# A change to a kernel

A Trainium2 kernel in Tile for eight cores. Each change is traced through the code before it is run; then its result is given, and at the end why.

## The inputs

From the reference program:

~~~python
D_MODEL = 1024
BATCH = 1
SEQ = 256
DEPTH = 2
GRID_W = 64
CTX_LEN = 256
N_MIXERS = 3
MOD_CHUNKS = 6
NORM_EPS = 1e-6
SGU_CHUNK = 128
SGU_WIDTH = 2 * D_MODEL
SGU_GROUPS = 8
SGU_GROUP_DIM = SGU_WIDTH // SGU_GROUPS
POOL_WINDOWS = (2, 4, 8, 16)
POOL_WIDTH = D_MODEL
POOL_GROUPS = len(POOL_WINDOWS)
POOL_GROUP_DIM = POOL_WIDTH // POOL_GROUPS
HEAD_DIM = 128
N_Q_HEADS = D_MODEL // HEAD_DIM
N_KV_HEADS = 2
Q_PER_KV = N_Q_HEADS // N_KV_HEADS
AXIS_DIM = HEAD_DIM // 2
ROPE_THETA = 10000.0
ATTN_BLOCK = 128
PEER_HEADS = 8
PEER_KEYS = 128
PEER_EXPERTS = PEER_KEYS * PEER_KEYS
PEER_TOPK = 16
PEER_QDIM = 256
PEER_HALF = PEER_QDIM // 2
PEER_CHUNK = 128
kernel_name = 'hybrid_diffusion_sgu_pool_gqa_peer'
_drawn_inputs = setup_float32
def setup_float32(seed: int = 0) -> dict:
    key = jax.random.key(0)
    ks = iter(jax.random.split(key, 32))
    def nrm(shape, scale):
        return jax.random.normal(next(ks), shape, jnp.float32) * scale
    d = D_MODEL
    n_sgu = len(range(0, DEPTH, N_MIXERS))
    n_pool = len(range(1, DEPTH, N_MIXERS))
    n_attn = len(range(2, DEPTH, N_MIXERS))
    qkv_w = (N_Q_HEADS + 2 * N_KV_HEADS) * HEAD_DIM
    return {
        'x': nrm((BATCH, SEQ, d), 1.0),
        'c': nrm((BATCH, d), 1.0),
        'ctx': nrm((BATCH, CTX_LEN, d), 1.0),
        'c_ctx': nrm((d,), 1.0),
        'ada_w': nrm((DEPTH, d, MOD_CHUNKS * d), 0.5 * d ** -0.5),
        'ada_b': nrm((DEPTH, MOD_CHUNKS * d), 0.02),
        'norm1_g': 1.0 + nrm((DEPTH, d), 0.05),
        'norm2_g': 1.0 + nrm((DEPTH, d), 0.05),
        'sgu_w_in': nrm((n_sgu, d, 2 * SGU_WIDTH), d ** -0.5),
        'sgu_v_gain': 1.0 + nrm((n_sgu, SGU_WIDTH), 0.05),
        'sgu_w_s': nrm((n_sgu, SGU_GROUPS, SGU_CHUNK, SGU_CHUNK), SGU_CHUNK ** -0.5),
        'sgu_b_s': 1.0 + nrm((n_sgu, SGU_GROUPS, SGU_CHUNK), 0.05),
        'sgu_w_out': nrm((n_sgu, SGU_WIDTH, d), SGU_WIDTH ** -0.5),
        'pool_w_in': nrm((n_pool, d, POOL_WIDTH), d ** -0.5),
        'pool_w_grp': nrm((n_pool, POOL_GROUPS, POOL_GROUP_DIM, POOL_GROUP_DIM), POOL_GROUP_DIM ** -0.5),
        'pool_scale': 1.0 + nrm((n_pool, POOL_WIDTH), 0.05),
        'pool_w_out': nrm((n_pool, POOL_WIDTH, d), POOL_WIDTH ** -0.5),
        'attn_w_qkv': nrm((n_attn, d, qkv_w), d ** -0.5),
        'attn_q_gain': 1.0 + nrm((n_attn, HEAD_DIM), 0.05),
        'attn_k_gain': 1.0 + nrm((n_attn, HEAD_DIM), 0.05),
        'attn_w_o': nrm((n_attn, N_Q_HEADS * HEAD_DIM, d), (N_Q_HEADS * HEAD_DIM) ** -0.5),
        'peer_w_q': nrm((DEPTH, d, PEER_HEADS * PEER_QDIM), d ** -0.5),
        'peer_k1': nrm((DEPTH, PEER_HEADS, PEER_KEYS, PEER_HALF), PEER_HALF ** -0.5),
        'peer_k2': nrm((DEPTH, PEER_HEADS, PEER_KEYS, PEER_HALF), PEER_HALF ** -0.5),
        'peer_u': nrm((DEPTH, PEER_EXPERTS, d), d ** -0.5),
        'peer_v': nrm((DEPTH, PEER_EXPERTS, d), PEER_HEADS ** -0.5),
        'final_gain': 1.0 + nrm((d,), 0.05),
    }
def setup_float32(seed=0):
    import zlib
    import numpy as np
    out = dict(_drawn_inputs(seed))
    spreads = {}
    factors = {'norm2_g': 2.966, 'sgu_v_gain': 4.01, 'sgu_b_s': 4.168, 'pool_scale': 4.04}
    for name, (base, spread) in spreads.items():
        noise = np.random.default_rng([zlib.crc32(name.encode()), seed]).standard_normal(out[name].shape)
        drawn = base * np.exp(spread * noise) if base else spread * noise
        out[name] = __import__('jax').numpy.asarray(drawn.astype(out[name].dtype))
    for name, factor in factors.items():
        out[name] = (out[name] * factor).astype(out[name].dtype)
    return out
def setup_inputs():
    return {k: jnp.asarray(v).astype(jnp.bfloat16) for k, v in setup_float32(0).items()}
~~~

## The kernel

This version passes the check below. Lines that stand in the diff are not repeated here, as marked.

~~~python
import numpy as np
import ml_dtypes
from concourse import mybir, bass
from concourse.kernels.custom_comms.mesh import (
    tile_mesh_allgather_device,
    tile_mesh_alltoall_device,
    tile_mesh_reducescatter_device,
)
A = mybir.AluOpType
F = mybir.ActivationFunctionType
BF = mybir.dt.bfloat16
F32 = mybir.dt.float32
I32 = mybir.dt.int32
RG = [list(range(8))]
EPS = 1e-6
AX = ("core_a", "core_b", "hbm")
def input_shard_spec():
    return {
        "c": (None, AX),
        "ada_w": (None, AX, None),
        "sgu_v_gain": (None, AX),
        "sgu_w_s": (None, AX, None, None),
        "sgu_b_s": (None, AX, None),
        "peer_w_q": (None, None, AX),
        "peer_k1": (None, AX, None, None),
        "peer_k2": (None, AX, None, None),
        "peer_u": (None, AX, None),
        "peer_v": (None, AX, None),
    }
def pool_matrices():
    t = np.arange(256)
    out = np.zeros((128, 2, 8, 256), np.float32)
    for g, w in enumerate((2, 4, 8, 16)):
        lo = np.clip(t - w // 2, 0, 256)
        hi = np.clip(t + w // 2, 0, 256)
        B = np.zeros((256, 256), np.float32)
        for a in range(256):
            B[a, lo[a]:hi[a]] = 1.0 / (hi[a] - lo[a])
            B[a, a] -= 1.0
        out[:, :, 2 * g:2 * g + 2, :] = B.T.reshape(2, 128, 256).transpose(1, 0, 2)[:, :, None, :]
    return out.astype(ml_dtypes.bfloat16)
def kernel(tc, ins, outs):
    nc = tc.nc
    V, S, G, T = nc.vector, nc.scalar, nc.gpsimd, nc.tensor
    dma = nc.sync.dma_start
    ET = mybir.EngineType
# ... lines 47 to 53 stand in the diff
        tc.sbuf_pool(name="w", bufs=1) as wp,
        tc.psum_pool(name="ps", bufs=2) as pp,
        tc.manual_schedule(engines={ET.PE, ET.DVE, ET.Activation, ET.SP, ET.Pool}),
# ... lines 57 to 64 stand in the diff
        ada0 = wp.tile([128, 48, 128], BF, name="ada0", tag="ada")
        S.dma_start(ada0[:, 0:16], ada_src[0][:, 0:2048].rearrange("p (j c) -> p j c", c=128))
        ident = cp.tile([128, 128], BF, name="ident")
        dma(ident[:], ident_d[:])
        x_tok = wp.tile([128, 2, 1024], BF, name="x_tok", tag="tmp4", bufs=3)
# ... lines 70 to 99 stand in the diff
        dma(x_o[:], xsrc[:, :, bass.ds(psp * 128, 128)])
        w_out = wp.tile([128, 16, 128], BF, name="w_out", tag="Gall0")
# ... lines 102 to 109 stand in the diff
        V.memset(euler[:], float(np.e))
        iotaX = cp.tile([128, 128, 16], BF, name="iotaX")
        G.iota(iotaX[:], [[1, 128], [0, 16]], base=0, channel_multiplier=0, allow_small_or_imprecise_dtypes=True)
        iota_i = cp.tile([128, 128], I32, name="iota_i")
# ... lines 114 to 121 stand in the diff
            chain.append(i)
        evac = [S.copy]
        def pump(gen, n, *engines):
            for q in range(n):
                evac[0] = engines[q % len(engines)]
                if next(gen, None) is None:
                    return
        CV, CS = V.tensor_copy, S.copy
        sc_ps = bank("m", [128, 1], BF)
        T.transpose(sc_ps[:], row_c[:], ident[0:1, 0:1])
        sc = cp.tile([128, 1], BF, name="sc")
        S.activation(sc[:], sc_ps[:], F.Silu)
        def mod_part(ada, js, name):
            n = len(js)
            ps = bank("m", [128, 8, n])
            for jj, j in enumerate(js):
                for k in range(8):
                    T.matmul(ps[:, k, jj:jj + 1], ada[:, 8 * j + k], sc[:], start=True, stop=True)
# ... lines 140 to 146 stand in the diff
                ns = []
                for (kind, o, i), sem in zip(parts, cc.sems):
                    kw = dict(repeat="R p f -> S p R f") if kind == "g" else dict(rearrange="R P S F -> S P R F")
                    ns.append(cc.remote_dma_broadcast_einops(o, i, remote_sem=sem, **kw))
                for (_, o, _), sem, n in zip(parts, cc.sems, ns):
                    cc.wait_inc(sem, n, acquire=[o])
# ... lines 153 to 161 stand in the diff
        ss = cp.tile([128, 2], F32, name="ss_x")
        junk = wp.tile([128, 2, 1024], BF, name="junk", tag="tmp4", bufs=3)
# ... lines 164 to 186 stand in the diff
        V.tensor_tensor(s1[:], m01[:, :, 0], vec1[:, 0:8], A.add)
# ... lines 188 to 199 stand in the diff
            kk = wp.tile([128, 2, 128], BF, name="kk", tag="kk", bufs=2)
            prefetch(kk[:, 0], ins["peer_k1"][l, 0])
            prefetch(kk[:, 1], ins["peer_k2"][l, 0])
            yield 1
            kps = bank("X", [128, 2, 128], BF)
            for j in range(2):
                T.transpose(kps[:, j], kk[:, j], ident[:])
            kT = wp.tile([128, 2, 128], BF, name="kT", tag="kT", bufs=2)
            evac[0](kT[:], kps[:])
            yield 1
            wqT = wp.tile([128, 2, 8, 128], BF, name="wqT", tag="Gall1")
            for j in range(2):
                ps = bank("X", [128, 8, 128], BF)
                for k in range(8):
                    T.transpose(ps[:, k], wq[:, k, j * 128:(j + 1) * 128], ident[:])
                evac[0](wqT[:, j], ps[:])
                yield 1
            for k2 in range(4):
                ps = bank("X", [128, 2, 2, 128])
                for kk_ in range(2):
                    for j in range(2):
# ... lines 221 to 253 stand in the diff
        for t in range(2):
            v_ps = bank("F", [128, 256])
            for k in range(8):
                T.matmul(v_ps[:], h[:, k, t * 128:(t + 1) * 128], w_in[:, k, 256:512], start=k == 0, stop=k == 7)
            S.activation(v_sb[:, t], v_ps[:], F.Gelu)
            V.tensor_tensor_reduce(vj[:, t], v_sb[:, t], v_sb[:, t], 1.0, 0.0, A.mult, A.add, accum_out=ssv[:, t:t + 1])
        part0 = mod_part(ada0, (2, 3, 4, 5), "l0")
        ssA = cp.tile([128, 8, 2], F32, name="ssA")
        land0 = cp.tile([128, 8, 4], F32, name="mland0")
        exchange(("g", ssA[:], ssv[:]), ("t", land0[:], part0[:]))
        r2_ps = bank("m", [128, NR2], BF)
        T.transpose(r2_ps[:], rows2[:], ident[0:NR2, 0:NR2])
        vec = cp.tile([128, NR2], F32, name="vec")
        V.tensor_copy(vec[:], r2_ps[:])
        xo_ps = bank("m", [128, 2, 128], BF)
        for t in range(2):
            T.transpose(xo_ps[:, t], x_o[:, t], ident[:])
        xown = wp.tile([128, 256], F32, name="xown", tag="xown", bufs=2)
        V.tensor_copy(xown[:], xo_ps[:].rearrange("p t c -> p (t c)"))
        for i in range(2):
            u_ps = bank("A", [128, 256])
            for k in range(8):
                T.matmul(u_ps[:], w_in[:, k, i * 128:(i + 1) * 128], h[:, k, :], start=k == 0, stop=k == 7)
            S.activation(uT[:, i], u_ps[:], F.Gelu)
        def stat_total(stA, name):
            t = cp.tile([128, 2], F32, name="sst_" + name)
            V.tensor_reduce(t[:], stA[:].rearrange("p r t -> p t r"), mybir.AxisListType.X, A.add)
            return t
        def own_mods(l, land, n):
            o = cp.tile([128, n], F32, name=f"own{l}")
            V.tensor_reduce(o[:], land[:].rearrange("p r j -> p j r"), mybir.AxisListType.X, A.add)
            b = 10 + 6 * l + 6 - n
            V.tensor_tensor(o[:], o[:], vec[:, b:b + n], A.add)
# ... lines 287 to 292 stand in the diff
        prodA = wp.tile([128, 2, 8, 256], BF, name="prodA", tag="s8b")
        for i in range(2):
            sv_ps = bank("F", [128, 2, 128])
            for t in range(2):
                T.matmul(sv_ps[:, t], v_sb[:, t, i * 128:(i + 1) * 128], wsR[:, t], start=True, stop=True)
            V.scalar_tensor_tensor(svb[:, i].rearrange("p (n t) -> p n t", n=2), sv_ps[:], vec[:, i:i + 1],
                                   bs_bc[:].unsqueeze(1).broadcast_to([128, 2, 128]), A.mult, A.add)
            V.tensor_tensor(prod[:, i], svb[:, i], uT[:, i], A.mult)
        exchange(*(("g", prodA[:, i], prod[:, i]) for i in range(2)))
        o0 = own_mods(0, land0, 4)
        def gain_own(scale, g, name):
            t = cp.tile([128, 1], F32, name=name)
# ... lines 305 to 314 stand in the diff
            xnew = wp.tile([128, 256], F32, name="xown", tag="xown", bufs=2)
            V.scalar_tensor_tensor(xnew[:], ps, gate, xold[:], A.mult, A.add)
            return xnew
        def partial_stats(xnew, name):
            sq = wp.tile([128, 256], BF, name="sqo", tag="sqo", bufs=2)
            S.activation(sq[:], xnew[:], F.Square)
            sps = bank("m", [128, 2])
            for t in range(2):
                T.matmul(sps[:, t:t + 1], sq[:, t * 128:(t + 1) * 128], ones[:, 0:1], start=True, stop=True)
            st = cp.tile([128, 2], F32, name="st_" + name)
            V.tensor_copy(st[:], sps[:])
            return st
        def gather_x(xnew, aown, name, extra=()):
            xb = wp.tile([128, 256], BF, name="xb", tag="xb", bufs=2)
            V.tensor_scalar(xb[:], xnew[:], aown, None, A.mult)
            st = partial_stats(xnew, name)
            xA = wp.tile([128, 8, 256], BF, name="xA", tag="xA")
            stA = cp.tile([128, 8, 2], F32, name="stA_" + name)
            exchange(("g", xA[:], xb[:]), ("g", stA[:], st[:]), *extra)
            return xA, stA
        def shift_row(sb, w, n, name):
            ps = bank("X", [128, n])
            for k in range(8):
                T.matmul(ps[:], sb[:, k], w[:, k], start=k == 0, stop=k == 7)
            c = wp.tile([128, n], F32, name=name)
            V.tensor_copy(c[:], ps[:])
            return c
        def spread(shift, name):
            sb = wp.tile([128, 8, 128], BF, name="sb_" + name, tag="sb")
            V.tensor_copy(sb[:], shift.unsqueeze(2).broadcast_to([128, 8, 128]))
            return sb
        def route(t, s_ps, rs, crow, mid=lambda: None):
            s_sb = wp.tile([128, 2, 128], F32, name="s_sb", tag="s_sb", bufs=2)
            V.scalar_tensor_tensor(s_sb[:].rearrange("p j n -> p (j n)"), s_ps[:], rs[:, t:t + 1], crow[:], A.mult, A.add)
            comp = wp.tile([128, 2, 128], I32, name="comp", tag="comp", bufs=2)
            V.scalar_tensor_tensor(comp[:], s_sb[:].bitcast(I32), -128,
                                   iota_i[:].unsqueeze(1).broadcast_to([128, 2, 128]), A.bitwise_and, A.bitwise_or)
            mid()
            top = wp.tile([128, 2, 16], F32, name="top", tag="top", bufs=2)
            mr = wp.tile([128, 2, 128], F32, name="mr", tag="mr", bufs=2)
            src = [comp[:, q].bitcast(F32) for q in range(2)]
            for q in range(2):
                V.max(top[:, q, 0:8], src[q])
            for q in range(2):
                V.match_replace(mr[:, q], top[:, q, 0:8], src[q], -3.0e38)
            for q in range(2):
                V.max(top[:, q, 8:16], mr[:, q])
            ti = top[:].bitcast(I32)
            idx = wp.tile([128, 2, 16], I32, name="idx", tag="idx", bufs=2)
            V.tensor_scalar(idx[:, 0], ti[:, 0], 127, 7, A.bitwise_and, A.logical_shift_left)
            val = wp.tile([128, 2, 16], I32, name="val", tag="val", bufs=2)
            V.tensor_scalar(val[:], ti, -128, None, A.bitwise_and)
            V.tensor_scalar(idx[:, 1], ti[:, 1], 127, None, A.bitwise_and)
            vf = val[:].bitcast(F32)
            NC = 100
            cand = wp.tile([128, NC], F32, name="cand", tag="cand", bufs=2)
            cidx = wp.tile([128, NC], I32, name="cidx", tag="cidx", bufs=2)
            for dstt, srct, op in ((cand, vf, A.add), (cidx, idx, A.bitwise_or)):
                for a0, na, nb, off in ((0, 4, 16, 0), (4, 12, 3, 64)):
                    V.tensor_tensor(dstt[:, off:off + na * nb].rearrange("p (a b) -> p a b", a=na),
                                    srct[:, 0, a0:a0 + na].unsqueeze(2).broadcast_to([128, na, nb]),
                                    srct[:, 1, 0:nb].unsqueeze(1).broadcast_to([128, na, nb]), op)
            comp2 = wp.tile([128, NC], I32, name="comp2", tag="comp2", bufs=2)
            V.scalar_tensor_tensor(comp2[:], cand[:].bitcast(I32), -16384, cidx[:], A.bitwise_and, A.bitwise_or)
            best = wp.tile([128, 16], F32, name="best", tag="best", bufs=2)
            mr2 = wp.tile([128, NC], F32, name="mr2", tag="mr2", bufs=2)
            src = comp2[:].bitcast(F32)
            V.max(best[:, 0:8], src)
            V.match_replace(mr2[:], best[:, 0:8], src, -3.0e38)
            V.max(best[:, 8:16], mr2[:])
            bi = best[:].bitcast(I32)
            pi = wp.tile([128, 3, 16], I32, name="pi", tag="pi", bufs=2)
            V.tensor_scalar(pi[:, 2], bi, -16384, None, A.bitwise_and)
# ... lines 388 to 405 stand in the diff
        def gate_sum(lt):
            z_ps = bank("m", [128, 16])
            T.matmul(z_ps[:], blk16[:], lt[:, 2], start=True, stop=True)
            return z_ps
        def gate_norm(lt, z_ps):
# ... lines 411 to 422 stand in the diff
            V.tensor_scalar(dg[:, 0], ident[:], rs[:, 0:1], None, A.mult)
            S.activation(dg[:, 1], ident[:], F.Copy, scale=rs[:, 1:2])
            r_ps = bank("m", [128, 256])
            T.matmul(r_ps[:], ones[:], dg[:].rearrange("p t c -> p (t c)"), start=True, stop=True)
            rsb = wp.tile([128, 256], BF, name="rsb", tag="rsb")
            S.copy(rsb[:], r_ps[:])
            fill("h")
            h = wp.tile([128, 8, 256], BF, name="h", tag="h")
# ... lines 431 to 439 stand in the diff
            OH1 = wp.tile([128, 2, 128, 16], BF, name="OH1", tag="OH1")
            Gs = wp.tile([128, 2, 128, 16], BF, name="Gs", tag="gs8")
            fs = wp.tile([128, 2, 8, 128], BF, name="fs", tag="tmp4", bufs=3)
            frs = wp.tile([128, 2, 128], BF, name="fr", tag="fr", bufs=2)
            a_ps = [None]
            def a_unit(i):
                if i % 2 == 0:
# ... lines 447 to 453 stand in the diff
            def onehots(t, lt, z):
                b3 = lambda c: lt[:, c].unsqueeze(1).broadcast_to([128, 128, 16])
                V.tensor_tensor(OH2[:, t], iotaX[:], b3(1), A.is_equal)
                V.tensor_tensor(OH1[:, t], iotaX[:], b3(0), A.is_equal)
                gate_norm(lt, z)
                V.tensor_tensor(OH1[:, t], OH1[:, t], b3(2), A.mult)
            def dense_gates(t):
                for b in range(4):
                    ps = bank("X", [128, 4, 128])
                    for j in range(4):
                        T.matmul(ps[:, j], OH2[:, t, :, 4 * b + j], OH1[:, t, :, 4 * b + j], start=True, stop=True)
                    S.copy(Gs[:, t, :, 4 * b:4 * b + 4], ps[:].rearrange("p j i -> p i j"))
                Gall = wp.tile([128, 8, 16, 16], BF, name=f"Gall{t}", tag=f"Gall{t}")
                tile_mesh_alltoall_device(tc, Gall[:].rearrange("p r i a -> p r (i a)"),
                                          Gs[:, t].rearrange("p (s i) j -> p s (i j)", s=8), replica_groups=RG)
                return Gall
            def weighted(t, i, Gall):
                nat = gA[:, i, t * 128:(t + 1) * 128].rearrange("p (r a) -> p r a", r=8)
# ... lines 472 to 492 stand in the diff
            pv = [bank("F", [128, 4, 128]) for _ in range(2)]
            for i in range(16):
                weighted(0, i, Gall0)
                for k in range(8):
                    T.matmul(pv[k // 4][:, k % 4], VT[:, i, k * 128:(k + 1) * 128], gA[:, i, 0:128], start=i == 0 and k % 4 == 0, stop=i == 15 and k % 4 == 3)
            fill("pv")
            CS(fs[:, 0, 0:4], pv[0][:])
            CV(fs[:, 0, 4:8], pv[1][:])
# ... lines 501 to 506 stand in the diff
                    k = 4 * k4 + j
                    for i in range(16):
                        T.matmul(ps[:, j], VT[:, i, k * 128:(k + 1) * 128], gA[:, i, 128:256], start=i == 0, stop=i == 15)
                if k4 == 0:
                    CS(fs[:, 1, 0:4], ps[:])
                else:
                    CS(fs[:, 1, 4:6], ps[:, 0:2])
                    CV(fs[:, 1, 6:8], ps[:, 2:4])
            tile_mesh_reducescatter_device(tc, frs[:, 1], fs[:, 1], "R p S f -> S p f", replica_groups=RG)
            fill("rs")
            return residual(frs[:].rearrange("p t c -> p (t c)"), gate, xown)
        pT = wp.tile([128, 8, 128], BF, name="pT")
        pwi = wp.tile([128, 8, 128], BF, name="pwi")
        bt = wp.tile([128, 2, 256], BF, name="bt")
# ... lines 521 to 534 stand in the diff
                    for dj in range(2):
                        for ci in range(2):
                            T.transpose(ps[:, g, dj, ci * 128:(ci + 1) * 128], wg[:, 2 * g2 + g, ci, dj * 128:(dj + 1) * 128], ident[:])
                evac[0](wgT[:, 2 * g2:2 * g2 + 2], ps[:])
                yield 1
            for g2 in range(2):
                ps = bank("X", [128, 4, 128])
                for g in range(2):
                    for ci in range(2):
                        for dj in range(2):
                            gg = 2 * g2 + g
                            T.matmul(ps[:, 2 * g + ci], wgT[:, gg, dj, ci * 128:(ci + 1) * 128], pwo[:, 2 * gg + dj], start=dj == 0, stop=dj == 1)
                evac[0](pT[:, 4 * g2:4 * g2 + 4], ps[:])
                yield 1
        def share(src, n, name):
            t = cp.tile([128, 8, n], F32, name=name)
# ... lines 551 to 576 stand in the diff
                state["o1"] = o1 = own_mods(1, land, 6)
                sh = cp.tile([128, 2], F32, name="sh_own")
                V.tensor_copy(sh[:, 0:1], o1[:, 0:1])
                V.tensor_copy(sh[:, 1:2], o1[:, 3:4])
# ... lines 581 to 596 stand in the diff
        for t in range(2):
            ps = bank("F", [128, 128])
            for k in range(8):
                T.matmul(ps[:], xA[:, k, t * 128:(t + 1) * 128], pwi[:, k], start=k == 0, stop=k == 7)
            V.scalar_tensor_tensor(z[:, t], ps[:], rs[:, t:t + 1], state["crowz"][:], A.mult, A.add)
        zp_ps = bank("F", [128, 256])
        for t in range(2):
            T.matmul(zp_ps[:], z[:, t], bt[:, t], start=t == 0, stop=t == 1)
        zp = wp.tile([128, 256], BF, name="zp")
# ... lines 606 to 625 stand in the diff
        for t in range(2):
            T.transpose(ps[:, t], xb[:, t * 128:(t + 1) * 128], ident[:])
        xbt = wp.tile([128, 256], BF, name="xbt", tag="xb", bufs=2)
        V.tensor_copy(xbt[:], ps[:].rearrange("p t c -> p (t c)"))
        st = partial_stats(xown, "f")
        xtA = wp.tile([128, 8, 256], BF, name="xtA", tag="h")
        stA = cp.tile([128, 8, 2], F32, name="stA_f")
        with tc.collective(replica_groups=RG, shared_outs=[xtA[:], stA[:]], sems=2) as cc:
            r0, r1 = cc.sems
            n1 = cc.remote_dma_broadcast_einops(stA[:], st[:], remote_sem=r1, repeat="R p f -> S p R f")
            n0 = cc.remote_dma_broadcast_einops(xtA[:], xbt[:], remote_sem=r0, repeat="R p f -> S p R f")
            cc.wait_inc(r1, n1, acquire=[stA[:]])
            cc.wait_inc(r0, n0, acquire=[xtA[:]])
        rsf = rstd_small(stat_total(stA, "f")[:], 1024, "f")
        xt4 = xtA[:].rearrange("p r (t c) -> p r t c", t=2)
        ot = wp.tile([128, 2, 8, 128], BF, name="ot", tag="tmp4", bufs=3)
        for t in range(2):
            V.tensor_scalar(ot[:, t], xt4[:, :, t], rsf[:, t:t + 1], None, A.mult)
            (dma if t else S.dma_start)(outs[0][0].rearrange("(t p) d -> p t d", p=128)[:, t], ot[:, t].rearrange("p r c -> p (r c)"))
~~~

## The check

Each version is built for the chip and then run in the instruction-level simulator with its race detector on. The run must end, and the outputs must be finite and agree with the reference within bounds. A version can fail by a data race, a semaphore race, a deadlock, NaN or inf, wrong values, a read of memory that it has not written, or a refusal by the build. The simulator fills memory that was never written with NaN and refuses most reads of bytes that still belong to an earlier tile. Tile gives a tile its slot at its first write; tiles of one tag take their slots in the order in which the code first writes them, while other ready work may be reordered; a deadlock over slots is found when the kernel is built.

## Change 1, to the kernel above

~~~diff
--- before.py
+++ after.py
@@ -47,7 +47,6 @@
     ident_d = nc.inline_tensor(np.eye(128, dtype=np.float32).astype(ml_dtypes.bfloat16), name="ident_c")
     blk = np.kron(np.eye(8), np.ones((16, 16))).astype(np.float32)
     blk_d = nc.inline_tensor(blk.astype(ml_dtypes.bfloat16), name="blk_c")
-    eye16_d = nc.inline_tensor(np.eye(16, dtype=np.float32), name="eye16_c")
     bt_d = nc.inline_tensor(pool_matrices(), name="bt_c")
     with (
         tc.sbuf_pool(name="c", bufs=1) as cp,
@@ -57,8 +56,6 @@
     ):
         def bank(tag, shape, dt=F32):
             return pp.tile(shape, dt, name="bank_" + tag, tag=tag, bufs=2)
-        psp = nc.sync.partition_id()
-        pac = S.partition_id()
         row_c = cp.tile([1, 128], BF, name="row_c")
         dma(row_c[:], ins["c"][:])
         ada_src = [ins["ada_w"][l] for l in range(2)]
@@ -70,30 +67,32 @@
         xsrc = ins["x"][0].rearrange("(t p) d -> p t d", p=128)
         dma(x_tok[:, 0], xsrc[:, 0])
         dma(x_tok[:, 1], xsrc[:, 1])
-        rr = lambda ap: ap.rearrange("(r p) -> r p", p=128)
-        rows1 = cp.tile([24, 128], BF, name="rows1")
-        S.dma_start(rows1[0:16], rr(ins["ada_b"][0, 0:2048]))
-        S.dma_start(rows1[16:24], rr(ins["norm1_g"][0]))
         ones = cp.tile([128, 128], BF, name="ones")
         V.memset(ones[:], 1.0)
         warm = cp.tile([128, 1], F32, name="warm")
         S.activation(warm[:], ones[:, 0:1], F.Silu)
+        psp = nc.sync.partition_id()
+        pgp = G.partition_id()
         w_in = wp.tile([128, 8, 512], BF, name="w_in", tag="s8a")
         wsrc = ins["sgu_w_in"][0].rearrange("(k p) c -> p k c", p=128)
         dma(w_in[:, :, 256:512], wsrc[:, :, bass.ds(psp * 256 + 2048, 256)])
         dma(w_in[:, :, 0:256], wsrc[:, :, bass.ds(psp * 256, 256)])
+        rr = lambda ap: ap.rearrange("(r p) -> r p", p=128)
+        rows1 = cp.tile([24, 128], BF, name="rows1")
+        G.dma_start(rows1[0:16], rr(ins["ada_b"][0, 0:2048]))
+        G.dma_start(rows1[16:24], rr(ins["norm1_g"][0]))
+        ws_raw = wp.tile([128, 128], BF, name="ws_raw")
+        dma(ws_raw[:], ins["sgu_w_s"][0, 0])
         dma(ada0[:, 16:48], ada_src[0][:, 2048:6144].rearrange("p (j c) -> p j c", c=128))
         NR2 = 27
         rows2 = cp.tile([NR2, 128], BF, name="rows2")
         def load_rows2():
-            S.dma_start(rows2[0:2], rr(ins["sgu_v_gain"][0]))
-            S.dma_start(rows2[2:10], rr(ins["pool_scale"][0]))
-            S.dma_start(rows2[10:22], ins["ada_b"].rearrange("l (j c) -> (l j) c", c=1024)[:, bass.ds(pac * 128, 128)])
-            S.dma_start(rows2[22:24], ins["norm1_g"][:, bass.ds(pac * 128, 128)])
-            S.dma_start(rows2[24:26], ins["norm2_g"][:, bass.ds(pac * 128, 128)])
-            S.dma_start(rows2[26:27], ins["final_gain"][:].unsqueeze(0)[:, bass.ds(pac * 128, 128)])
-        ws_raw = wp.tile([128, 128], BF, name="ws_raw")
-        dma(ws_raw[:], ins["sgu_w_s"][0, 0])
+            G.dma_start(rows2[0:2], rr(ins["sgu_v_gain"][0]))
+            G.dma_start(rows2[2:10], rr(ins["pool_scale"][0]))
+            G.dma_start(rows2[10:22], ins["ada_b"].rearrange("l (j c) -> (l j) c", c=1024)[:, bass.ds(pgp * 128, 128)])
+            G.dma_start(rows2[22:24], ins["norm1_g"][:, bass.ds(pgp * 128, 128)])
+            G.dma_start(rows2[24:26], ins["norm2_g"][:, bass.ds(pgp * 128, 128)])
+            G.dma_start(rows2[26:27], ins["final_gain"][:].unsqueeze(0)[:, bass.ds(pgp * 128, 128)])
         bs_bc = cp.tile([128, 128], BF, name="bs_bc")
         dma(bs_bc[:], ins["sgu_b_s"][0, 0].partition_broadcast(128))
         x_o = wp.tile([128, 2, 128], BF, name="x_o")
@@ -102,8 +101,6 @@
         dma(w_out[:], ins["sgu_w_out"][0].rearrange("(k p) c -> p k c", p=128)[:, :, bass.ds(psp * 128, 128)])
         blk16 = cp.tile([128, 128], BF, name="blk16")
         dma(blk16[:], blk_d[:])
-        eye16 = cp.tile([16, 16], F32, name="eye16")
-        dma(eye16[:], eye16_d[:])
         mhalf = cp.tile([128, 2], F32, name="mhalf")
         V.memset(mhalf[:], -0.5)
         euler = cp.tile([128, 16], F32, name="euler")
@@ -114,8 +111,13 @@
         G.iota(iota_i[:], [[1, 128]], base=0, channel_multiplier=0)
         DEPTH = 3
         chain = []
-        def prefetch(dst, src):
+        def sync_after(i, other):
+            tc.add_manual_dep(i.ins, other.ins.name,
+                              mybir.DependencyInfo(mybir.DependencyClass.Sync, mybir.DependencyReason.DATA), reason="prefetch gate")
+        def prefetch(dst, src, gate=None):
             i = dma(dst, src)
+            if gate is not None:
+                sync_after(i, gate)
             if len(chain) >= DEPTH:
                 tc.add_manual_dep(i.ins, chain[-DEPTH].ins.name,
                                   mybir.DependencyInfo(mybir.DependencyClass.Sync, mybir.DependencyReason.DATA), reason="prefetch depth")
@@ -140,7 +142,6 @@
             part = cp.tile([128, 8, n], F32, name="part_" + name)
             V.tensor_copy(part[:], ps[:])
             return part
-        load_rows2()
         def exchange(*parts):
             outs_ = [o for _, o, _ in parts]
             with tc.collective(replica_groups=RG, shared_outs=outs_, sems=len(parts)) as cc:
@@ -153,9 +154,10 @@
         p01 = mod_part(ada0, (0, 1), "m01")
         all01 = cp.tile([128, 8, 16], F32, name="all01")
         exchange(("g", all01[:], p01[:].rearrange("p k j -> p (k j)")))
+        last_ms = [None]
         def rstd_small(ss, n, name):
             ms = cp.tile([128, 2], F32, name="ms", tag="ms", bufs=2)
-            V.tensor_scalar(ms[:], ss, 1.0 / n, EPS, A.mult, A.add)
+            last_ms[0] = V.tensor_scalar(ms[:], ss, 1.0 / n, EPS, A.mult, A.add)
             rs = cp.tile([128, 2], F32, name="rs_" + name)
             G.tensor_tensor(rs[:], ms[:], mhalf[:], A.pow)
             return rs
@@ -164,23 +166,14 @@
         S.activation(junk[:, 1], x_tok[:, 1], F.Square, accum_out=ss[:, 1:2])
         V.tensor_tensor_reduce(junk[:, 0], x_tok[:, 0], x_tok[:, 0], 1.0, 0.0, A.mult, A.add, accum_out=ss[:, 0:1])
         rs = rstd_small(ss[:], 1024, "x")
+        load_rows2()
         xn = wp.tile([128, 2, 1024], BF, name="xn", tag="tmp4", bufs=3)
         for t in range(2):
             V.tensor_scalar(xn[:, t], x_tok[:, t], rs[:, t:t + 1], None, A.mult)
-        xnT = wp.tile([128, 8, 256], BF, name="xnT", tag="tmp4", bufs=3)
-        for t in range(2):
-            ps = bank("X", [128, 8, 128], BF)
-            for k in range(8):
-                T.transpose(ps[:, k], xn[:, t, k * 128:(k + 1) * 128], ident[:])
-            (CV if t else CS)(xnT[:, :, t * 128:(t + 1) * 128], ps[:])
         r1_ps = bank("m", [128, 24], BF)
         T.transpose(r1_ps[:], rows1[:], ident[0:24, 0:24])
         vec1 = cp.tile([128, 24], F32, name="vec1")
         V.tensor_copy(vec1[:], r1_ps[:])
-        wsT_ps = bank("m", [128, 128], BF)
-        T.transpose(wsT_ps[:], ws_raw[:], ident[:])
-        wsT = cp.tile([128, 128], BF, name="wsT")
-        V.tensor_copy(wsT[:], wsT_ps[:])
         m01 = cp.tile([128, 8, 2], F32, name="m01")
         V.tensor_reduce(m01[:].rearrange("p k j -> p (k j)"), all01[:].rearrange("p r f -> p f r"), mybir.AxisListType.X, A.add)
         s1 = cp.tile([128, 8], F32, name="s1")
@@ -188,12 +181,22 @@
         a1 = cp.tile([128, 8], F32, name="a1")
         V.tensor_tensor(a1[:], m01[:, :, 1], vec1[:, 8:16], A.add)
         V.scalar_tensor_tensor(a1[:], a1[:], 1.0, vec1[:, 16:24], A.add, A.mult)
+        xnT = wp.tile([128, 8, 256], BF, name="xnT", tag="tmp4", bufs=3)
+        for t in range(2):
+            ps = bank("X", [128, 8, 128], BF)
+            for k in range(8):
+                T.transpose(ps[:, k], xn[:, t, k * 128:(k + 1) * 128], ident[:])
+            (CV if t else CS)(xnT[:, :, t * 128:(t + 1) * 128], ps[:])
         h = wp.tile([128, 8, 256], BF, name="h", tag="h")
         for k in range(8):
             if k % 4 == 3:
                 S.activation(h[:, k], xnT[:, k], F.Identity, bias=s1[:, k:k + 1], scale=a1[:, k:k + 1])
             else:
                 V.tensor_scalar(h[:, k], xnT[:, k], a1[:, k:k + 1], s1[:, k:k + 1], A.mult, A.add)
+        wsT_ps = bank("m", [128, 128], BF)
+        T.transpose(wsT_ps[:], ws_raw[:], ident[:])
+        wsT = cp.tile([128, 128], BF, name="wsT")
+        V.tensor_copy(wsT[:], wsT_ps[:])
         def peer_fold(l, wk):
             wq = wp.tile([128, 8, 256], BF, name="wq", tag="stg", bufs=5)
             prefetch(wq[:], ins["peer_w_q"][l].rearrange("(k p) c -> p k c", p=128))
@@ -221,33 +224,37 @@
                         T.matmul(ps[:, kk_, j], wqT[:, j, 2 * k2 + kk_], kT[:, j], start=True, stop=True)
                 evac[0](wk[:, 2 * k2:2 * k2 + 2], ps[:].rearrange("p a b c -> p a (b c)"))
                 yield 1
-        def load_u(l, UT):
+        VT = wp.tile([128, 16, 1024], BF, name="VT", tag="VT")
+        UTs = []
+        def load_u(l, gate=None):
             usrc = ins["peer_u"][l].rearrange("(i p) d -> p i d", p=128)
             raws = []
-            for b in range(8):
-                raw = wp.tile([128, 2, 1024], BF, name="uraw", tag="stg", bufs=5)
-                for j in range(2):
-                    prefetch(raw[:, j], usrc[:, 2 * b + j])
+            for i in range(16):
+                if l == 0 or i >= 8:
+                    raw = VT[:, i]
+                else:
+                    if i % 2 == 0:
+                        st = wp.tile([128, 2, 1024], BF, name="uraw", tag="stg", bufs=5)
+                    raw = st[:, i % 2]
+                prefetch(raw, usrc[:, i], gate if i < 3 else None)
                 raws.append(raw)
+                if l and i == 7:
+                    yield 1
             yield 1
-            for b in range(8):
-                raw = raws[b]
-                for j in range(2):
-                    ps = bank("X", [128, 8, 128], BF)
-                    for k in range(8):
-                        T.transpose(ps[:, k], raw[:, j, k * 128:(k + 1) * 128], ident[:])
-                    evac[0](UT[:, 2 * b + j], ps[:])
-                    yield 1
-        def load_v(l):
-            VT = wp.tile([128, 16, 1024], BF, name="VT", tag="VT")
+            for i in range(16):
+                ps = bank("X", [128, 8, 128], BF)
+                for k in range(8):
+                    T.transpose(ps[:, k], raws[i][:, k * 128:(k + 1) * 128], ident[:])
+                if i == 0:
+                    UTs.append(wp.tile([128, 16, 8, 128], BF, name="UT", tag="UT"))
+                evac[0](UTs[l][:, i], ps[:])
+                yield 1
+        def load_v(l, gate):
             vsrc = ins["peer_v"][l].rearrange("(i p) d -> p i d", p=128)
             for b in range(16):
-                prefetch(VT[:, b], vsrc[:, b])
-            return VT
+                prefetch(VT[:, b], vsrc[:, b], gate if b < 3 else None)
         wk0 = wp.tile([128, 8, 256], BF, name="wk", tag="wk", bufs=2)
         bg_fold0 = peer_fold(0, wk0)
-        UT0 = wp.tile([128, 16, 8, 128], BF, name="UT", tag="UT")
-        bg_u0 = load_u(0, UT0)
         sgu = wp.tile([128, 5, 2, 256], BF, name="sgu", tag="gs8")
         v_sb, vj, uT, svb, prod = (sgu[:, i] for i in range(5))
         ssv = cp.tile([128, 2], F32, name="ssv")
@@ -287,6 +294,8 @@
             return o
         pump(bg_fold0, 3, CS)
         rsv = rstd_small(stat_total(ssA, "v")[:], 2048, "v")
+        bg_u0 = load_u(0, last_ms[0])
+        pump(bg_u0, 1, CS)
         wsR = cp.tile([128, 2, 128], BF, name="wsR")
         for t in range(2):
             V.tensor_scalar(wsR[:, t], wsT[:], rsv[:, t:t + 1], None, A.mult)
@@ -305,10 +314,12 @@
             V.scalar_tensor_tensor(t[:], scale, 1.0, g, A.add, A.mult)
             return t
         pump(bg_fold0, 8, CS, CV)
-        pump(bg_u0, 2, CV)
+        pump(bg_u0, 1, CS)
         a2_0 = gain_own(o0[:, 2:3], vec[:, 24:25], "a2own0")
         y_ps = bank("F", [128, 256])
         for i in range(2):
+            if i:
+                pump(bg_u0, 1, CS)
             for r in range(8):
                 T.matmul(y_ps[:], w_out[:, 2 * r + i], prodA[:, i, r], start=i == 0 and r == 0, stop=i == 1 and r == 7)
         def residual(ps, gate, xold):
@@ -388,18 +399,18 @@
             V.tensor_scalar(pi[:, 0], bi, 7, 127, A.logical_shift_right, A.bitwise_and)
             V.tensor_scalar(pi[:, 1], bi, 127, None, A.bitwise_and)
             bv = pi[:, 2].bitcast(F32)
-            pk = wp.tile([128, 3, 16], F32, name="pk", tag="pk", bufs=2)
+            pk = wp.tile([128, 3, 16], BF, name="pk", tag="pk", bufs=2)
             dl = wp.tile([128, 16], F32, name="dl", tag="dl", bufs=2)
             V.tensor_scalar(dl[:], bv, bv[:, 0:1], None, A.subtract)
             V.tensor_copy(pk[:, 0:2], pi[:, 0:2])
             G.tensor_tensor(pk[:, 2], euler[:], dl[:], A.pow)
-            land = wp.tile([16, 3, 8, 16], F32, name="land", tag="land", bufs=2)
+            land = wp.tile([16, 3, 8, 16], BF, name="land", tag="land", bufs=2)
             tile_mesh_alltoall_device(tc, land[:], pk[:], "R (S a) c k -> S a c R k", replica_groups=RG)
             return land
         def gates(land):
             lt_ps = bank("m", [128, 3, 16])
             for c in range(3):
-                T.matmul(lt_ps[:, c], land[:, c].rearrange("a r k -> a (r k)"), eye16[:], start=True, stop=True)
+                T.matmul(lt_ps[:, c], land[:, c].rearrange("a r k -> a (r k)"), ident[0:16, 0:16], start=True, stop=True)
             lt = wp.tile([128, 3, 16], BF, name="lt", tag="lt", bufs=2)
             V.tensor_copy(lt[:], lt_ps[:])
             return lt
@@ -411,12 +422,12 @@
             rz = wp.tile([128, 16], F32, name="rz", tag="rz", bufs=2)
             V.reciprocal(rz[:], z_ps[:])
             V.tensor_tensor(lt[:, 2], lt[:, 2], rz[:], A.mult)
-        def peer(l, xA, stA, s2, crow, wk, UT, VT, gate, xown, fill):
+        def peer(l, xA, stA, s2, crow, wk, gate, xown, fill):
             s_ps = []
             for t in range(2):
                 ps = bank("F", [128, 256])
                 for k in range(8):
-                    T.matmul(ps[:], xA[:, k, t * 128:(t + 1) * 128], wk[:, k], start=k == 0, stop=k == 7)
+                    state["scores"] = T.matmul(ps[:], xA[:, k, t * 128:(t + 1) * 128], wk[:, k], start=k == 0, stop=k == 7)
                 s_ps.append(ps)
             rs = rstd_small(stat_total(stA, f"p{l}")[:], 1024, f"p{l}")
             dg = wp.tile([128, 2, 128], BF, name="dg", tag="dg")
@@ -431,9 +442,9 @@
             def normalise():
                 for q in range(2):
                     V.tensor_tensor(h[:, 4 * q:4 * q + 4], xA[:, 4 * q:4 * q + 4], rsb[:].unsqueeze(1).broadcast_to([128, 4, 256]), A.mult)
-                for k in (0, 1, 2, 3, 6, 7):
+                for k in (0, 1, 2, 3, 6):
                     S.activation(h[:, k], h[:, k], F.Identity, bias=s2[:, k:k + 1])
-                for k in (4, 5):
+                for k in (4, 5, 7):
                     V.tensor_scalar(h[:, k], h[:, k], s2[:, k:k + 1], None, A.add)
             gA = wp.tile([128, 16, 256], BF, name="gA", tag="s8a")
             OH2 = wp.tile([128, 2, 128, 16], BF, name="OH2", tag="s8b")
@@ -447,7 +458,7 @@
                     a_ps[0] = bank("A", [128, 2, 256])
                 ps = a_ps[0]
                 for k in range(8):
-                    T.matmul(ps[:, i % 2], UT[:, i, k], h[:, k], start=k == 0, stop=k == 7)
+                    T.matmul(ps[:, i % 2], UTs[l][:, i, k], h[:, k], start=k == 0, stop=k == 7)
                 if i % 2:
                     S.activation(gA[:, i - 1:i + 1], ps[:], F.Gelu)
                 fill("a")
@@ -472,21 +483,21 @@
                 V.tensor_tensor(nat, nat, Gall[:, :, i], A.mult)
             land0 = route(0, s_ps[0], rs, crow, normalise)
             land1 = route(1, s_ps[1], rs, crow)
-            for i in range(9):
+            for i in range(8):
                 a_unit(i)
             lt0 = gates(land0)
-            a_unit(9)
+            a_unit(8)
             z0 = gate_sum(lt0)
             onehots(0, lt0, z0)
-            for i in range(10, 13):
+            for i in range(9, 12):
                 a_unit(i)
             lt1 = gates(land1)
             Gall0 = dense_gates(0)
-            a_unit(13)
+            a_unit(12)
             z1 = gate_sum(lt1)
             onehots(1, lt1, z1)
-            a_unit(14)
-            a_unit(15)
+            for i in range(13, 16):
+                a_unit(i)
             fill("g0")
             Gall1 = dense_gates(1)
             fill("g1")
@@ -501,6 +512,7 @@
             tile_mesh_reducescatter_device(tc, frs[:, 0], fs[:, 0], "R p S f -> S p f", replica_groups=RG)
             for i in range(16):
                 weighted(1, i, Gall1)
+            fill("pv1")
             for k4 in range(2):
                 ps = bank("A", [128, 4, 128])
                 for j in range(4):
@@ -521,14 +533,14 @@
         def pool_fold():
             pwo = wp.tile([128, 8, 128], BF, name="pwo", tag="tmp4", bufs=3)
             prefetch(pwo[:], ins["pool_w_out"][0].rearrange("(k p) c -> p k c", p=128)[:, :, bass.ds(psp * 128, 128)])
-            wg = wp.tile([128, 4, 2, 256], BF, name="wg", tag="stg", bufs=5)
+            wg = wp.tile([128, 4, 2, 256], BF, name="wg", tag="tmp4", bufs=3)
             prefetch(wg[:], ins["pool_w_grp"][0].rearrange("g (i p) d -> p g i d", p=128))
             prefetch(pwi[:], ins["pool_w_in"][0].rearrange("(k p) c -> p k c", p=128)[:, :, bass.ds(psp * 128, 128)])
             prefetch(bt[:], bt_d[:].rearrange("p a g t -> p a (g t)")[:, :, bass.ds(psp * 256, 256)])
             yield 1
             for k in range(8):
                 S.activation(pwo[:, k], pwo[:, k], F.Copy, scale=vec[:, 2 + k:3 + k])
-            wgT = wp.tile([128, 4, 2, 256], BF, name="wgT", tag="stg", bufs=5)
+            wgT = wp.tile([128, 4, 2, 256], BF, name="wgT", tag="gs8")
             for g2 in range(2):
                 ps = bank("X", [128, 2, 2, 256], BF)
                 for g in range(2):
@@ -551,26 +563,29 @@
             exchange(("g", t[:], src))
             return t
         s2_0 = share(o0[:, 1:2], 1, "s2_0")[:, :, 0]
-        pump(bg_u0, 3, CS, CV)
+        pump(bg_u0, 1, CS)
         xown = residual(y_ps[:], o0[:, 0:1], xown)
         xA, stA = gather_x(xown, a2_0[:, 0:1], "p0")
+        pump(bg_u0, 2, CV, CS)
         crow0 = shift_row(spread(s2_0, "p0"), wk0, 256, "crow0")
-        pump(bg_u0, 10, CS, CV)
-        VT = load_v(0)
+        pump(bg_u0, 5, CV, CS)
         wk1 = wp.tile([128, 8, 256], BF, name="wk", tag="wk", bufs=2)
         bg_pool = pool_fold()
         bg_fold1 = peer_fold(1, wk1)
-        pump(bg_pool, 1, CS)
+        bg_u1 = load_u(1)
         ada1 = wp.tile([128, 48, 128], BF, name="ada1", tag="ada")
-        for b in range(6):
-            prefetch(ada1[:, 8 * b:8 * b + 8], ada_src[1][:, 1024 * b:1024 * b + 1024].rearrange("p (j c) -> p j c", c=128))
-        pump(bg_fold1, 1, CS)
         state = {}
         def fill0(where):
             if where == "h":
                 pump(bg_u0, 20, CS, CV)
+                load_v(0, state["scores"])
+                pump(bg_pool, 1, CS)
+                for b in range(6):
+                    prefetch(ada1[:, 8 * b:8 * b + 8], ada_src[1][:, 1024 * b:1024 * b + 1024].rearrange("p (j c) -> p j c", c=128))
+                pump(bg_fold1, 1, CS)
             elif where == "g1":
                 state["part1"] = mod_part(ada1, (0, 1, 2, 3, 4, 5), "l1")
+                pump(bg_u1, 1, CS)
             elif where == "pv":
                 land = cp.tile([128, 8, 6], F32, name="mland1")
                 exchange(("t", land[:], state["part1"][:]))
@@ -581,16 +596,15 @@
                 state["sh1"] = share(sh[:], 2, "sh1")
                 state["a1"] = gain_own(o1[:, 1:2], vec[:, 23:24], "a1own1")
                 state["a2"] = gain_own(o1[:, 4:5], vec[:, 25:26], "a2own1")
+            elif where == "pv1":
+                state["sb1"] = spread(state["sh1"][:, :, 0], "q1")
             elif where == "rs":
-                pump(bg_pool, 10, CS, CV)
-                state["sb1"] = spread(state["sh1"][:, :, 0], "q1")
                 state["crowz"] = shift_row(state["sb1"], pwi, 128, "crowz")
-        xown = peer(0, xA, stA, s2_0, crow0, wk0, UT0, VT, o0[:, 3:4], xown, fill0)
+                pump(bg_pool, 10, CS)
+                pump(bg_u1, 2, CS)
+        xown = peer(0, xA, stA, s2_0, crow0, wk0, o0[:, 3:4], xown, fill0)
         o1 = state["o1"]
-        UT1 = wp.tile([128, 16, 8, 128], BF, name="UT", tag="UT")
-        bg_u1 = load_u(1, UT1)
         xA, stA = gather_x(xown, state["a1"][:, 0:1], "q1")
-        pump(bg_u1, 1, CS)
         pump(bg_fold1, 8, CS, CV)
         rs = rstd_small(stat_total(stA, "q1")[:], 1024, "q1")
         z = wp.tile([128, 2, 128], BF, name="z")
@@ -606,20 +620,21 @@
         V.tensor_copy(zp[:], zp_ps[:])
         zA = wp.tile([128, 8, 256], BF, name="zA", tag="Gall0")
         exchange(("g", zA[:], zp[:]))
-        pump(bg_u1, 4, CS, CV)
+        pump(bg_u1, 3, CS, CV)
         y_ps = bank("F", [128, 256])
         for k in range(8):
             T.matmul(y_ps[:], pT[:, k], zA[:, k], start=k == 0, stop=k == 7)
         xown = residual(y_ps[:], o1[:, 2:3], xown)
         s2_1 = state["sh1"][:, :, 1]
         xA, stA = gather_x(xown, state["a2"][:, 0:1], "p1")
+        pump(bg_u1, 2, CV, CS)
         crow1 = shift_row(spread(s2_1, "p1"), wk1, 256, "crow1")
-        pump(bg_u1, 6, CS, CV)
+        pump(bg_u1, 4, CV, CS)
         def fill1(where):
             if where == "h":
                 pump(bg_u1, 20, CS, CV)
-        VT = load_v(1)
-        xown = peer(1, xA, stA, s2_1, crow1, wk1, UT1, VT, o1[:, 5:6], xown, fill1)
+                load_v(1, state["scores"])
+        xown = peer(1, xA, stA, s2_1, crow1, wk1, o1[:, 5:6], xown, fill1)
         xb = wp.tile([128, 256], BF, name="xb", tag="xb", bufs=2)
         V.tensor_scalar(xb[:], xown[:], vec[:, 26:27], None, A.mult)
         ps = bank("F", [128, 2, 128], BF)
~~~

### Trace

1. Inventory, in diff order.
 - `eye16_d` goes; `psp`/`pac` move or vanish; `pgp = G.partition_id()` is new.
 - rows1 and rows2 loads go from the Activation queue to Pool; `ws_raw` loads earlier; `load_rows2()` is called after the first `rstd_small`.
 - `prefetch` gains a gate; `last_ms` keeps an instruction.
 - The xnT block and the wsT block move down.
 - `load_u`/`load_v` share one VT tile (tag VT, 32 KiB per partition); UT (tag UT) is created on first evacuation.
 - Pump counts change; pk and land become BF and `gates` uses `ident[0:16, 0:16]`.
 - peer loses UT and VT; h column 7 goes to Vector; a_unit order shifts.
 - wg takes tag tmp4 and wgT takes gs8.
 - Fills `h`, `g1`, `pv1`, `rs` are rearranged.

2. Names. `pac` was used only in `load_rows2`, where `pgp` replaces it. `psp` is now set before its first use, `w_in`. `eye16` was read only by `gates`. `peer` reads VT, UTs and `state` from the enclosing scope: VT and UTs are made before `load_v`, and `state = {}` stands before the call `xown = peer(0, ...)`. `bg_u1`, `bg_pool` and `bg_fold1` also precede that call. All names resolve.

3. rows1 and rows2. rows1[0:16] and [16:24] cover 24 rows; rows2 covers 0:2, 2:10, 10:22, 22:24, 24:26, 26:27, which is 27. The readers are `T.transpose(r1_ps...)` and `T.transpose(r2_ps...)`, both later in the code, so Tile orders them by data. The DMAs neither cast nor transpose, and the Trainium skill's DMA page allows plain copies from GpSimd.

4. Moved xnT. tmp4 has three slots: x_tok, junk, xn, then xnT takes x_tok's slot. Does x_tok have a later reader? Its readers are the two square passes and `V.tensor_scalar(xn[:, t], x_tok[:, t], ...)`, all before xnT. h reads xnT, a1 and s1, all written above it. wsT is written before its reader `wsR`.

5. Gates. `sync_after` makes a DMA depend on `last_ms[0]`, the Vector instruction of `rstd_small(..., "v")`, or on `state["scores"]`. `load_u(0, last_ms[0])` follows `rsv`, so the argument is that instruction. `state["scores"]` is last set at t=1, k=7, before `fill("h")` calls `load_v`. Could a stalled SP queue close a cycle? Both targets come earlier in the code and need only earlier work, so every added wait points backwards.

6. Layer 0 VT by hand. First pump: i=0..15 all write `VT[:, i]`, yield. Then one pump transposes i=0 from `raws[0]` and creates UTs[0]; one inside the y_ps loop takes i=1; one takes 2; two take 3, 4; five take 5 to 9; `pump(bg_u0, 20, ...)` in `h` takes 10 to 15 and ends. Then `load_v(0, ...)` overwrites VT[:, b]. Is any U row still unread? No: row 15's transpose is issued before, and Tile records the write-after-read on the same tile. a_units start after `h`, when all 16 UT rows have been written.

7. Layer 1. `g1` pumps once: i=0..7 go to four stg tiles, then the yield at `if l and i == 7`. stg order is wq0, wq1, four uraw: six tiles on five slots; the sixth needs wq0, whose last transpose ran in fold 0, before peer 0. `rs` pumps twice: i=8..15 write VT[:, 8] to [:, 15], then transpose 0 creates UTs[1]. Does layer 0 still need VT there? Both `pv` products and the k4 loop are above `fill("rs")`, so those readers are earlier. UT has one slot; UT0's last reader a_unit(15) is earlier too. Remaining pumps 3, 2, 4, 20 finish rows 1 to 15 before `load_v(1, ...)`.

8. The transpose inside the y_ps accumulation. y_ps holds a bank of tag F; the transposes write tag X, another bank. The Trainium skill's PSUM page says a transpose clears bits over its own bank only, so the open y_ps group keeps its partial sums.

9. tmp4 and gs8 in peer 0. After xnT the writers are pwo and wg (fill `h`), then fs (after `fill("pv")`). pwo takes junk's slot, wg takes xn's, fs takes xnT's; all three have been read out by then. pwo and wg stay until `pump(bg_pool, 10, CS)` in `rs`, while no fourth tile is wanted. Peer 1's fs and ot come after that. gs8: sgu, Gs, wgT, Gs. wgT is first written in `rs`, after `dense_gates(1)` sent Gs; its last readers are in the same pump, before peer 1's Gs. wgT is 4096 bytes in an 8192-byte slot. Is a cycle possible? Every predecessor's last access is earlier in the code, so none.

10. Other fills. ada1 (tag ada) is loaded in `h` and read in `g1`; ada0's last reader, part0, is long before. `pv1` reads `state["sh1"]`, set in `pv`. Tag sb has one slot: sb_p0 is consumed by crow0, sb_q1 by crowz in `rs`, sb_p1 after that. pwi, loaded in `h`, precedes crowz. wqT of fold 1 takes Gall1 after peer 0, when Gall1's last reader `weighted(1, ...)` is done.

11. bf16 route. pk columns 0 and 1 hold integers 0 to 127, exact in bf16; column 2 was already rounded to bf16 in lt. The matmul takes land [16, 128] and ident [16, 16], both bf16 with K=16, and writes fp32 into PSUM: legal, and it reproduces land transposed. The three outputs sit in disjoint columns and each is complete. Pool's pow reads euler and dl and writes pk in SBUF, not PSUM.

12. a_unit order: 0–7, 8, 9–11, 12, 13–15, all sixteen once. The pair 8/9 straddles `gates` and `onehots`, which use tag m, so bank A stays held by that pair; the odd member's start flag clears bits of a finished half only. h columns: (0,1,2,3,6) and (4,5,7) cover eight.

13. Space: no tag grows, eye16 leaves, and pk and land shrink; no sum is needed.

14. Weighing. No fault was found. The riskiest new access is the U rows 8 to 15 of layer 1 landing in VT; it closes because `fill("rs")` stands after the k4 loop's `T.matmul(ps[:, j], VT[:, i, ...` and Tile orders the overwrite. What remains is a builder objection to a gate on a matmul, or to a Pool queue load with a `pgp` offset, and no printed line suggests either. The version is expected to pass.

Verdict before the run: it passes the check (chance of passing: 86 in 100).

### Result

The version passed the check.

## Why change 1 passed

A near version deadlocked:

~~~text
concourse.bass_interp.DeadlockException: Deadlock detected!
Tile uraw_1127 (needed by I-1128, InstDMACopy from kernel.py::118) is waiting for a slot of tag 'stg' of pool 'w' (bufs=5); all of that tag's slots are held by uraw_1118, uraw_1121, uraw_1124, wg_649, wq_659.
If the tiles on a line above must be live at the same time, raise bufs= for their tag or give some of them another tag.
Core 0, ins I-1129, InstDMACopy from kernel.py::118 deadlocked waiting for instruction I-1128, InstDMACopy from kernel.py::118 to start in instruction I-1129
[cut]
~~~

From that version to this one (the hunks that bear on the fault; 7 others are left out):

~~~diff
--- before.py
+++ after.py
@@ -226,9 +226,10 @@
                 yield 1
         VT = wp.tile([128, 16, 1024], BF, name="VT", tag="VT")
-        def load_u(l, UT, gate=None):
+        UTs = []
+        def load_u(l, gate=None):
             usrc = ins["peer_u"][l].rearrange("(i p) d -> p i d", p=128)
             raws = []
             for i in range(16):
-                if l == 0 or i >= 10:
+                if l == 0 or i >= 8:
                     raw = VT[:, i]
                 else:
@@ -238,4 +239,6 @@
                 prefetch(raw, usrc[:, i], gate if i < 3 else None)
                 raws.append(raw)
+                if l and i == 7:
+                    yield 1
             yield 1
             for i in range(16):
@@ -537,5 +541,5 @@
             for k in range(8):
                 S.activation(pwo[:, k], pwo[:, k], F.Copy, scale=vec[:, 2 + k:3 + k])
-            wgT = wp.tile([128, 4, 2, 256], BF, name="wgT", tag="stg", bufs=5)
+            wgT = wp.tile([128, 4, 2, 256], BF, name="wgT", tag="gs8")
             for g2 in range(2):
                 ps = bank("X", [128, 2, 2, 256], BF)
@@ -567,12 +571,12 @@
         pump(bg_u0, 5, CV, CS)
         wk1 = wp.tile([128, 8, 256], BF, name="wk", tag="wk", bufs=2)
-        UT1 = wp.tile([128, 16, 8, 128], BF, name="UT", tag="UT")
         bg_pool = pool_fold()
         bg_fold1 = peer_fold(1, wk1)
-        bg_u1 = load_u(1, UT1)
+        bg_u1 = load_u(1)
         ada1 = wp.tile([128, 48, 128], BF, name="ada1", tag="ada")
         state = {}
         def fill0(where):
             if where == "h":
+                pump(bg_u0, 20, CS, CV)
                 load_v(0, state["scores"])
                 pump(bg_pool, 1, CS)
@@ -580,5 +584,4 @@
                     prefetch(ada1[:, 8 * b:8 * b + 8], ada_src[1][:, 1024 * b:1024 * b + 1024].rearrange("p (j c) -> p j c", c=128))
                 pump(bg_fold1, 1, CS)
-                pump(bg_u0, 20, CS, CV)
             elif where == "g1":
                 state["part1"] = mod_part(ada1, (0, 1, 2, 3, 4, 5), "l1")
@@ -630,7 +633,7 @@
         def fill1(where):
             if where == "h":
+                pump(bg_u1, 20, CS, CV)
                 load_v(1, state["scores"])
-                pump(bg_u1, 20, CS, CV)
-        xown = peer(1, xA, stA, s2_1, crow1, wk1, UT1, o1[:, 5:6], xown, fill1)
+        xown = peer(1, xA, stA, s2_1, crow1, wk1, o1[:, 5:6], xown, fill1)
         xb = wp.tile([128, 256], BF, name="xb", tag="xb", bufs=2)
         V.tensor_scalar(xb[:], xown[:], vec[:, 26:27], None, A.mult)
~~~

The place most likely to break is the five-slot tag `stg` while layer 1's U rows load. In the near version `load_u` sent rows with `i >= 10` to VT, so rows 0 to 9 needed five `uraw` tiles, while `wg` and fold 1's `wq` also held `stg`. The message lists just that: `uraw_1118, uraw_1121, uraw_1124, wg_649, wq_659` hold all five slots and `uraw_1127` waits. `wg` and `wq` are released only by later pumps of `bg_pool` and `bg_fold1`, and the blocked DMA I-1128 is on the in-order queue with I-1129 behind it.

In this version `if l == 0 or i >= 8:` needs four `uraw` tiles, and `name="wg", tag="tmp4"` with `wgT` on `gs8` takes the pool weights out of `stg`. At `g1` the holders are fold 1's `wq` and four `uraw`: five tiles on five slots, with nothing waiting on a later release. The generator's `if l and i == 7:` yield also holds back the VT rows until `rs`, after the last reads of layer 0's VT. In `fill0`, `pump(bg_u0, 20, CS, CV)` now precedes `load_v(0, ...)`, so U rows are transposed before V overwrites them.

On a chip. No chip run of this version is shown, and a pass in the simulator leaves that open.

The trace in hindsight. The forecast was right. Step 7 decided it: four `uraw` tiles plus two `wq` on five slots, the first `wq` already free. Step 6 closes layer 0's VT reuse and step 9 the moved `wg` and `wgT`.

Step 9 claims more than the code shows in its slot map: tmp4's write order is x_tok, junk, xn, xnT, pwo, wg, fs, and three slots taken in turn give junk's to pwo, xn's to wg and xnT's to fs only if slots rotate; the code fixes no such map, and only the count of three live tiles matters. The same holds for "xnT takes x_tok's slot" in step 4, and "all three have been read out" is loose, since no printed line reads `junk`.

Step 12 is false in "The pair 8/9 straddles `gates` and `onehots`": `lt0 = gates(land0)` stands before `a_unit(8)`, and what lies between `a_unit(8)` and `a_unit(9)` is `gate_sum` and `onehots`. The step also leaves out the pair 12/13, which straddles `gate_sum(lt1)` and `onehots(1, lt1, z1)` in the same way. Neither slip changes the verdict, because that work does not take a bank of tag A.

Step 14's doubts, a gate on a matmul and a Pool load at a `pgp` offset, are settled by the build and run passing.

To carry over. When a change moves prefetched tiles between pool tags, list for each tag the tiles live at each first write, and check that every slot needed is freed by work that stands earlier in the code than the waiting load.
